# A change to a kernel

A Trainium2 kernel in raw Bass. Each change is traced through the code before it is run; then its result is given, and at the end why.

## The inputs

From the reference program:

~~~python
D_MODEL = 1024
BATCH = 1
SEQ = 512
DEPTH = 2
DEC_BATCH = 8
DEC_SEQ = 8
PAST_LEN = 4096
PAGE_SIZE = 128
N_AB = (DEPTH + 1) // 2
N_C = DEPTH // 2
D_A = D_MODEL // 2
POOL_WINDOWS = (2, 4, 8, 16)
N_POOL_GROUPS = len(POOL_WINDOWS)
POOL_GROUP = D_A // N_POOL_GROUPS
POOL_BUF = max(POOL_WINDOWS) - 1
D_B = D_MODEL // 2
CONV_K = 31
CONV_BUF = CONV_K - 1
D_C = D_MODEL
H_C = 8
CHUNK = 128
D_FF = 2816
FFN_K = 3
FFN_BUF = FFN_K - 1
EPS = 1e-6
kernel_name = "pool_conv_sgu_hybrid_step"
_drawn_inputs = setup_inputs
def setup_inputs(seed: int = 0) -> dict:
    key = jax.random.key(seed)
    ks = jax.random.split(key, 32)
    f32 = jnp.float32
    def nrm(k, shape, scale):
        return jax.random.normal(k, shape, f32) * scale
    return {
        "x_prompt": nrm(ks[0], (BATCH, SEQ, D_MODEL), 1.0),
        "x_sample": nrm(ks[1], (DEC_BATCH, DEC_SEQ, D_MODEL), 1.0),
        "state_pool": nrm(ks[2], (N_AB, DEC_BATCH, POOL_BUF, D_A), 1.0),
        "state_conv": nrm(ks[3], (N_AB, DEC_BATCH, CONV_BUF, D_B), 0.5),
        "state_ffn": nrm(ks[4], (DEPTH, DEC_BATCH, FFN_BUF, 2 * D_FF), 1.0),
        "mix_norm": 1.0 + nrm(ks[5], (DEPTH, D_MODEL), 0.02),
        "w_in_ab": nrm(ks[6], (N_AB, D_MODEL, D_A + 2 * D_B), D_MODEL ** -0.5),
        "pool_w": nrm(ks[7], (N_AB, N_POOL_GROUPS, POOL_GROUP, POOL_GROUP), POOL_GROUP ** -0.5),
        "pool_scale": 0.5 + nrm(ks[8], (N_AB, D_A), 0.05),
        "conv_w": nrm(ks[9], (N_AB, CONV_K, D_B), CONV_K ** -0.5),
        "conv_b": nrm(ks[10], (N_AB, D_B), 0.02),
        "conv_norm_g": 1.0 + nrm(ks[11], (N_AB, D_B), 0.02),
        "conv_norm_b": nrm(ks[12], (N_AB, D_B), 0.02),
        "w_out_ab": nrm(ks[13], (N_AB, D_A + D_B, D_MODEL), (D_A + D_B) ** -0.5),
        "w_in_c": nrm(ks[14], (N_C, D_MODEL, 2 * D_C), D_MODEL ** -0.5),
        "sgu_norm_g": 1.0 + nrm(ks[15], (N_C, D_C), 0.02),
        "sgu_norm_b": nrm(ks[16], (N_C, D_C), 0.02),
        "sgu_w": nrm(ks[17], (N_C, H_C, CHUNK, CHUNK), 0.5 * CHUNK ** -0.5),
        "sgu_bias": 1.0 + nrm(ks[18], (N_C, H_C, CHUNK), 0.1),
        "w_out_c": nrm(ks[19], (N_C, D_C, D_MODEL), D_C ** -0.5),
        "ffn_norm": 1.0 + nrm(ks[20], (DEPTH, D_MODEL), 0.02),
        "w_up": nrm(ks[21], (DEPTH, D_MODEL, 2 * D_FF), D_MODEL ** -0.5),
        "ffn_conv_w": nrm(ks[22], (DEPTH, FFN_K, 2 * D_FF), FFN_K ** -0.5),
        "ffn_conv_b": nrm(ks[23], (DEPTH, 2 * D_FF), 0.02),
        "w_down": nrm(ks[24], (DEPTH, D_FF, D_MODEL), D_FF ** -0.5),
        "final_norm": 1.0 + nrm(ks[25], (D_MODEL,), 0.02),
    }
def setup_inputs(seed=0):
    import zlib
    import numpy as np
    out = dict(_drawn_inputs(seed))
    spreads = {}
    factors = {'conv_b': 3.019,
     'conv_norm_g': 5.11,
     'conv_norm_b': 6.106,
     'sgu_norm_g': 23.207,
     'sgu_norm_b': 23.243,
     'ffn_conv_b': 3.2,
     'final_norm': 22.058,
     'pool_scale': 4.872,
     'ffn_norm': 2.768,
     'sgu_bias': 3.212}
    for name, (base, spread) in spreads.items():
        noise = np.random.default_rng([zlib.crc32(name.encode()), seed]).standard_normal(out[name].shape)
        drawn = base * np.exp(spread * noise) if base else spread * noise
        out[name] = __import__('jax').numpy.asarray(drawn.astype(out[name].dtype))
    for name, factor in factors.items():
        out[name] = (out[name] * factor).astype(out[name].dtype)
    return out
~~~

## The kernel

This version passes the check below. Parts that the changes do not touch are left out, as marked.

~~~python
from contextlib import ExitStack
import concourse.bass as bass
from concourse import mybir
F32 = mybir.dt.float32
F32R = mybir.dt.float32r
ALU = mybir.AluOpType
ACT = mybir.ActivationFunctionType
P = 128
PSUM_BANK = 512
WINDOWS = (2, 4, 8, 16)
def hybrid_trunk(nc, x_prompt, x_sample, state_pool, state_conv, state_ffn, mix_norm, w_in_ab, pool_w,
                 pool_scale, conv_w, conv_b, conv_norm_g, conv_norm_b, w_out_ab, w_in_c, sgu_norm_g,
# ... lines 13 to 15 left out
    _, PR, D = x_prompt.shape
    NS, DS, _ = x_sample.shape
    SM = NS * DS
    T = PR + SM
    HALF = T // 2
    KD = D // P
    DH = D // 2
    KH = DH // P
    DF = w_down.shape[1]
    KF = DF // P
    GROUPS = ((0, 8), (8, 8), (16, KF - 16))
# ... lines 27 to 34 stand in the diff
    EPS = 1e-6
    RT = CH + 1
    U_IN0 = 0
    N_IN0 = 3 * KH
    U_OUT0 = U_IN0 + N_IN0
    U_FFN0 = U_OUT0 + 2 * KD
    N_FFN = 2 * KF + len(GROUPS) * KD
    U_IN1 = U_FFN0 + N_FFN
    U_OUT1 = U_IN1 + 2 * KD
    U_FFN1 = U_OUT1 + KD
    U_FFN = (U_FFN0, U_FFN1)
# ... lines 46 to 53 stand in the diff
    for g, u in zip(POOL_ORDER, POOL_UNIT):
        IN0[u] = g
    assert KH == 4 and not any(u % 4 for u in (U_OUT0, U_FFN0, U_IN1, U_OUT1, U_FFN1, *U_GROUP))
    def tiles_of(u):
        if U_OUT0 <= u < U_FFN0:
            return KH
        for f in U_FFN:
# ... lines 61 to 81 left out
    GL = CB + PR + NS * (CB + DS)
# ... lines 83 to 91 left out
    with ExitStack() as ctx:
        def sb(name, shape, dt=F32):
            return ctx.enter_context(nc.sbuf_tensor(name, shape, dt))
        def sem(name):
            return ctx.enter_context(nc.semaphore(name))
        ctx.enter_context(nc.allow_non_contiguous_dma(reason="small state rows"))
        X = sb("residual", [P, KD, T])
        xh = sb("x_hi", [P, KD, T], F32R)
        xl = sb("x_lo", [P, KD, T], F32R)
        hh = sb("h_hi", [P, KD, T], F32R)
        hl = sb("h_lo", [P, KD, T], F32R)
# ... lines 103 to 106 left out
        state_T = sb("ffn_state_T", [P, 2, NS * FB, 2 * KF])
# ... lines 108 to 110 left out
        sq = sb("squares", [P, 2, T])
        sqacc = sb("squares_sum", [P, T])
        poolw = sb("pool_w_sb", [P, KH, P])
        eps = sb("eps", [P, 1])
        std = sb("std", [P, RT])
# ... lines 116 to 129 left out
        x_rows = cut(0, RT, D)
        conv_o = cut(0, KH, T)
        ag = cut(KH * T, 4, T)
        X1 = RT * D
        par_rows = cut(X1, 6, P)
        pool_rows = cut(X1 + 6 * P, DH)
        conv_rows = cut(X1 + 6 * P + DH, 2, DH)
        pool_tmp = [cut(2 * KH * T, XL), cut(2 * KH * T + XL, XL)]
        D0 = 2 * KH * T + 2 * XL + 2
        d_t = [cut(D0, T), cut(D0 + T, T), sq[:, 0, :], sq[:, 1, :]]
# ... lines 140 to 145 stand in the diff
        out_rows0 = [ag[:, 0, 0:DH], ag[:, 1, 0:DH], pool_tmp[0][:, 0:DH], pool_tmp[1][:, 0:DH]]
        state_rows = cut(XA0 + KH * XL, 2 * NS * FB * 2 * KF // P, P)
        up = cut(0, 2, UL)
        cv = cut(2 * UL, 3, CL)
        F0 = 2 * UL + 3 * CL
        stash = cut(F0, (FB + NS * FB), 2 * KF)
        stash_rows = cut(F0 + (FB + NS * FB) * 2 * KF, 7, P)
        F1 = F0 + (FB + NS * FB) * 2 * KF + 7 * P
        xg = cut(F1, 2, T)
        y_rows = cut(F1 + 2 * T, RT, D)
        V = cut(0, KD, T)
# ... lines 157 to 164 left out
        PS = ctx.enter_context(nc.psum_tensor("psum", [P, 8, PSUM_BANK], F32))
        acc = lambda slot: PS[:, 2 * slot:2 * slot + 2, 0:HALF]
        S0, S1, M0, M1 = 4, 5, 6, 7
        halves = lambda v: v.rearrange("p (a t) -> p a t", a=2)
        smp = lambda v, n=DS: v.rearrange("p (s t) -> p s t", t=n)
        ld_x = [sem(f"ld_x{q}") for q in range(KD // 2)]
        ld_xs, ld_mix = sem("ld_x_samples"), sem("ld_mix_norm")
        ld_p0, ld_par, ld_pw = sem("ld_p0"), sem("ld_par"), sem("ld_pool_w")
        ld_cs, ld_fs, ld_gw, ld_gb = sem("ld_conv_state"), sem("ld_ffn_state"), sem("ld_gate_w"), sem("ld_gate_b")
        raw_ready = [sem("raw_ready0"), sem("raw_ready1")]
        hi_ready, lo_ready, unit_done, acc_free = sem("w_hi_ready"), sem("w_lo_ready"), sem("unit_done"), sem("acc_free")
        const_ready, ident_ready, corr_ready = sem("const_ready"), sem("ident_ready"), sem("corr_ready")
        p0_T, p0_ready, xs_ready, xT = sem("p0_T"), sem("p0_ready"), sem("xs_ready"), sem("x_T")
        setup_T, setup_ready = sem("setup_T"), sem("setup_ready")
        x_ready, xh_ready, xl_ready = sem("x_ready"), sem("xh_ready"), sem("xl_ready")
        sq_ready, sq_added = sem("sq_ready"), sem("sq_added")
        var_mm, std_ready, rinv_ready, diag_ready = sem("var_mm"), sem("std_ready"), sem("rinv_ready"), sem("diag_ready")
        bc_mm, rstd_ready = sem("bc_mm"), sem("rstd_ready")
# ... lines 183 to 194 stand in the diff
        tap0_ready, tap1_ready, tap_ready = sem("tap0_ready"), sem("tap1_ready"), sem("tap_ready")
        silu_ready, h_ready, pad_ready, stash_ready = sem("silu_ready"), sem("h_ready"), sem("pad_ready"), sem("stash_ready")
        stash_T, stash_rows_ready, st_ffn = sem("stash_T"), sem("stash_rows_ready"), sem("st_ffn")
        gw_T, gw_copied, gw_ready = sem("gate_w_T_mm"), sem("gate_w_copied"), sem("gate_w_ready")
        bw_zero, bw_ready = sem("block_w_zero"), sem("block_w_ready")
        vsum = sem("vsum")
        vsq_ready, vsq_added = sem("vsq_ready"), sem("vsq_added")
        vn_ready, va_ready, v_T = sem("vn_ready"), sem("va_ready"), sem("v_T")
        vrow_ready, st_v, z_mm, zb_ready = sem("vrow_ready"), [sem("st_v0"), sem("st_v1")], sem("z_mm"), sem("zb_ready")
        uz_ready = sem("uz_ready")
        y_row_done = sem("y_row_done")
# ... lines 206 to 213 stand in the diff
            return par[:, bass.ds(i + PC[name], 1)]
        @block.sync
        def _(sp):
            def load(slot, u, src, nk):
                if not isinstance(u, int) or u >= 2:
                    sp.wait_ge(lo_ready, u - 1)
                sp.dma_start(w_raw[slot][:, 0:nk * P].rearrange("p (k n) -> p k n", k=nk), src)\
# ... lines 221 to 237 left out
            sp.dma_start(pool_rows[0:NS * PB, :], state_pool.rearrange("l s r d -> (l s r) d")).then_inc(ld_par, 16)
            sp.dma_start(par_rows[0:TAPS * KH, 1, :], conv_w.rearrange("l k (t p) -> (l k t) p", p=P)).then_inc(ld_par, 16)
# ... lines 240 to 283 left out
        def _(pe):
            def products(q, k, r_at, nk, rh, rl, first, final):
                for n, (w, r) in enumerate(((w_hi, rh), (w_hi, rl), (w_lo, rh))):
                    for half in range(2):
                        last = nc.tensor.matmul(PS[:, 2 * (q % 2) + half, 0:HALF], w[q][:, k * P:(k + 1) * P],
                                                r[:, r_at, half * HALF:(half + 1) * HALF],
                                                start=(first and n == 0), stop=(final and n == 2))
                return last
# ... lines 292 to 295 left out
            def unit(q, u, nk, rh, rl, ready=None, base=0, middle=None, r0=0, order=None):
                weights(u)
                order = order or range(nk)
                for at, k in enumerate(order):
                    if ready is not None:
                        pe.wait_ge(ready, base + at + 1)
                    last = products(q, k, r0 + k, nk, rh, rl, at == 0, at == nk - 1)
                    if middle is not None and at == nk // 2:
                        middle()
                last.then_inc(unit_done, 1)
# ... lines 306 to 315 left out
            def row_sums(src, first=True, final=True):
                for r in range(RT):
                    lo = r * P if r < CH else T - P
                    last = nc.tensor.matmul(PS[:, S0, r:r + 1], src[:, lo:lo + P], ones[:, 0:1],
                                            start=(first and r == 0), stop=(final and r == RT - 1),
                                            skip_group_check=True)
                return last
            def spread(r):
                pe.wait_ge(diag_ready, r + 1)
                nc.tensor.matmul(PS[:, M0, 0:PR], ones[:, :], diag[:, 0:CH, :], start=True, stop=True)
                nc.tensor.matmul(PS[:, M1, 0:SM], ones[:, :], diag[:, CH, P - SM:P], start=True, stop=True)\
                    .then_inc(bc_mm, 1)
# ... lines 328 to 340 left out
            def first_products(k):
                for q in range(2):
# ... lines 343 to 345 left out
                    last = products(q, k, k, KD, xh, xl, k == 0, k == KD - 1)
# ... lines 347 to 366 left out
            for c in range(KH):
                last = nc.tensor.transpose(PS[:, S1, c * NS * PB:(c + 1) * NS * PB],
                                           pool_rows[0:NS * PB, c * P:(c + 1) * P], ident[0:NS * PB, 0:NS * PB])
            last.then_inc(setup_T, 1)
            spread(0)
            at = 0
            for b, n in ((1, TAPS * KH), (2, FBLK), (3, FBLK), (4, FBLK), (5, FBLK)):
                last = nc.tensor.transpose(PS[:, S0, at:at + n], par_rows[0:n, b, :], ident[0:n, 0:n])
                at += n
            last.then_inc(setup_T, 1)
            pe.wait_ge(ld_cs, 32)
            pe.wait_ge(rstd_ready, 1)
            pe.wait_ge(p0_ready, 2)
            for b in range(2):
                for c in range(KH):
                    last = nc.tensor.transpose(PS[:, M0 + b, c * 4 * CB:(c + 1) * 4 * CB],
                                               conv_rows[0:4 * CB, b, c * P:(c + 1) * P],
                                               ident[0:4 * CB, 0:4 * CB])
                last.then_inc(setup_T, 1)
            def conv_taps(c):
                pe.wait_ge(glu_ready, 2 * c + 2)
# ... lines 388 to 394 stand in the diff
                    last = nc.tensor.matmul(PS[:, S1, 0:SM], tap_w[:, n, :],
                                            smp(glu[:, c, CB + PR:GL], CB + DS)[:, :, k:k + DS],
                                            start=(n == 0), stop=(n == PE_TAPS - 1))
                last.then_inc(conv_mm, 1)
            def pool_map(n):
                pe.wait_ge(d_ready, n + 1)
                if n == 0:
                    pe.wait_ge(ld_pw, 16)
                    pe.wait_ge(setup_ready, 4)
                else:
                    pe.wait_ge(ya_read, n)
                for half in range(2):
                    last = nc.tensor.matmul(PS[:, M0 + half, 0:HALF], poolw[:, POOL_ORDER[n], :],
                                            d_t[n][:, half * HALF:(half + 1) * HALF], start=True, stop=True)
                last.then_inc(pool_mm, 1)
            def conv_mean(c):
                for half in range(2):
                    last = nc.tensor.matmul(PS[:, M0 + half, 0:HALF], ones[:, :],
                                            conv_o[:, c, half * HALF:(half + 1) * HALF],
                                            start=(c == 0), stop=(c == KH - 1))
                return last
            def in_units(*us):
                for u in us:
# ... lines 418 to 466 stand in the diff
            for c in range(KH):
                last = nc.tensor.transpose(PS[0:SM, M1, c * P:(c + 1) * P], new_glu[:, c, :], ident[:, :])
            last.then_inc(so_T, 1)
            for m in range(1, 6):
                yb_unit(m)
            nb = 2 * NS * FB * 2 * KF // P
            pe.wait_ge(so_rows, 4)
            pe.wait_ge(ld_fs, 16)
            for b in range(nb):
                bank, c = (M0, M1, S1)[b // 4], b % 4
                last = nc.tensor.transpose(PS[:, bank, c * P:(c + 1) * P], state_rows[:, b, :], ident[:, :])
            last.then_inc(fs_T, 1)
# ... lines 479 to 484 left out
            def ffn(layer):
                n = 2 * layer + 1
                r = (2, 5)[layer]
                for g, ((t0, nt), ub) in enumerate(zip(GROUPS, U_GROUP)):
# ... lines 489 to 507 left out
                    if last_group:
# ... lines 509 to 511 left out
                        for b in range(7):
                            n_ = FB * 2 * KF if b == 0 else min(P, (FB + NS * FB) * 2 * KF - at)
                            last = nc.tensor.transpose(PS[0:n_, (M0, M1)[b // 4], (b % 4) * P:(b % 4 + 1) * P],
# ... lines 515 to 572 left out
            for half in range(2):
                last = nc.tensor.matmul(PS[:, S0 + half, 0:HALF], ones[:, :], sq[:, 0, half * HALF:(half + 1) * HALF],
# ... lines 575 to 609 left out
        def _(act):
            act.dma_start(par_rows[0:2 * KD, 0, :], flat(mix_norm)).then_inc(ld_mix, 16)
            act.dma_start(x_rows[0:SM, CH, :], xs_rows).then_inc(ld_xs, 16)
# ... lines 613 to 617 left out
            def split_n(u):
                if u < N_UNITS:
                    split(u % 4, u, u // 2, tiles_of(u))
            def norm_in(n, m, r, gname, gi):
                gain_hi(n, m, gname, gi)
                square(n, m, r)
            def gain_hi(n, m, gname, gi):
                act.wait_ge(*((x_ready, m + 1) if n == 0 else (acc_free, X_FINAL[n] + m + 1)))
                nc.scalar.activation(xh[:, m, :], X[:, m, :], ACT.Identity, bias=0.0,
                                     scale=pcol(gname, gi)).then_inc(xh_ready, 1)
# ... lines 628 to 641 stand in the diff
                act.wait_ge(bc_mm, r + 1)
                nc.scalar.activation(dst[:, 0:PR], PS[:, M0, 0:PR], ACT.Copy)
                nc.scalar.activation(dst[:, PR:T], PS[:, M1, 0:SM], ACT.Copy).then_inc(rstd_ready, 1)
            act.wait_ge(p0_T, 1)
            nc.scalar.activation(par[:, 0:2 * KD], PS[:, 0, 0:2 * KD], ACT.Copy).then_inc(p0_ready, 1)
            act.wait_ge(p0_ready, 1)
            for m in range(KD):
                act.wait_ge(xT, m + 1)
                nc.scalar.activation(X[:, m, PR:T], PS[:, S0 + 2 * (m % 2) + 1, 0:SM], ACT.Copy).then_inc(xs_ready, 1)
# ... lines 651 to 658 left out
            nc.scalar.activation(par[:, 2 * KD:NP0], PS[:, M1, P + 2 * KD:P + NP0], ACT.Copy).then_inc(p0_ready, 1)
            split_n(3)
            act.wait_ge(setup_T, 2)
            nc.scalar.activation(par[:, NP0:NPAR], PS[:, S0, 0:NPAR - NP0], ACT.Copy).then_inc(setup_ready, 1)
            for c in range(KH):
                last = nc.scalar.activation(
                    smp(xa[:, c, PB + PR:XL], PB + DS)[:, :, 0:PB],
                    smp(PS[:, S1, c * NS * PB:(c + 1) * NS * PB], PB), ACT.Copy)
            last.then_inc(setup_ready, 1)
            for b in range(2):
                act.wait_ge(setup_T, 3 + b)
                for c in range(KH):
                    last = nc.scalar.activation(
                        smp(glu[:, c, CB + PR:GL], CB + DS)[:, 4 * b:4 * b + 4, 0:CB],
                        smp(PS[:, M0 + b, c * 4 * CB:(c + 1) * 4 * CB], CB), ACT.Copy)
                last.then_inc(setup_ready, 1)
            def diagonals(c):
                if c:
                    act.wait_ge(conv_mm, c)
                else:
# ... lines 679 to 689 stand in the diff
                nc.scalar.activation(halves(d_t[n]), PS[:, M0:M1 + 1, 0:HALF], ACT.Identity, bias=0.0,
                                     scale=pcol("pool_scale", g)).then_inc(ya_read, 1)
                act.wait_ge(ya_read, n + 1)
                nc.scalar.activation(hh[:, g, :], d_t[n], ACT.Copy).then_inc(ya_hi, 1)
            diagonals(0)
            for u in range(1, N_IN0):
                split_n(u + 3)
                if u == 1:
# ... lines 698 to 719 stand in the diff
                act.dma_start(dst, dst_rows[0:n, :]).then_inc(st_out, 16)
            def conv_square(c):
# ... lines 722 to 745 stand in the diff
                        act.wait_ge(cn_ready, c + 1)
                        nc.scalar.activation(conv_o[:, c, :], conv_o[:, c, :], ACT.Silu, bias=pcol("conv_norm_b", c),
# ... lines 748 to 753 stand in the diff
                    act.wait_ge(so_T, 2)
                    state_rows_out(3, M0, CB, out_rows0[0], conv_prompt[0, 0])
                    state_rows_out(4, M1, SM, out_rows0[1], conv_sample[0, :, CB - DS:CB, :])
                if m == 6:
                    act.wait_ge(fs_T, 1)
                    st = state_T[:, :, :, :].rearrange("p l a b -> p (l a b)")
                    for b, (bank, n) in enumerate(((M0, 4 * P), (M1, 4 * P), (S1, 3 * P))):
# ... lines 761 to 763 left out
            def ffn(layer):
                n = 2 * layer + 1
                r = (2, 5)[layer]
                for g, ((t0, nt), ub) in enumerate(zip(GROUPS, U_GROUP)):
                    u0 = U_FFN[layer] + ub
                    c0 = layer * KF + t0
                    def product_hi(i):
                        act.wait_ge(h_ready, i + (c0 + 1))
                        dst = hh[:, i, :] if isinstance(i, int) else \
# ... lines 773 to 776 left out
                    def step(i, ahead, before=None, start=False):
                        for j in range(2):
# ... lines 779 to 787 left out
                            nc.scalar.activation(cv[:, j, :], up[:, j, 0:CL], ACT.Identity,
                                                 bias=pcol("ffn_conv_b", ti + layer * 2 * KF),
                                                 scale=pcol("ffn_conv_w", ti + layer * FK * 2 * KF)).then_inc(tap0_ready, 1)
# ... lines 791 to 805 left out
                    for m in range(KD):
# ... lines 807 to 820 left out
                        else:
# ... lines 822 to 824 left out
                            nc.scalar.activation(xg[:, m % 2, :], X[:, m, :], ACT.Identity, bias=0.0,
                                                 scale=pcol("final_norm", m)).then_inc(xg_ready, 1)
# ... lines 827 to 829 left out
            def stash_rows_out(layer):
# ... lines 831 to 835 left out
                nc.scalar.activation(sr[:, P:4 * P], PS[:, M0, P:4 * P], ACT.Copy).then_inc(stash_rows_ready, 1)
# ... lines 837 to 847 left out
            def take_y(m):
                act.wait_ge(y_T, m + 1)
                nc.scalar.activation(y_rows[:, 0:CH, m * P:(m + 1) * P],
                                     PS[:, M0, :].rearrange("p (r c) -> p r c", r=CH), ACT.Copy).then_inc(yrow_ready, 1)
                nc.scalar.activation(y_rows[P - SM:P, CH, m * P:(m + 1) * P], PS[P - SM:P, M1, 0:P], ACT.Copy)\
                    .then_inc(yrow_ready, 1)
            ffn(0)
            def v_square(m):
# ... lines 856 to 862 stand in the diff
                nc.scalar.activation(dst, V[:, m, :], ACT.Square).then_inc(vsq_ready, 1)
            split_n(U_IN1 + 3)
            root(3, D)
            take_rstd(3, rstd)
            split_n(U_IN1 + 4)
            act.wait_ge(gw_T, 1)
            act.wait_ge(ld_gb, 16)
            nc.scalar.activation(gate_w_T[:, 0:4, :], PS[:, M0, :].rearrange("p (h i) -> p h i", h=4), ACT.Copy)
            nc.scalar.activation(gate_w_T[:, 4:8, :], PS[:, M1, :].rearrange("p (h i) -> p h i", h=4), ACT.Copy)\
                .then_inc(gw_copied, 1)
            for m in range(2, KD):
                split_n(U_IN1 + m + 3)
                if m == 5:
                    act.wait_ge(gw_ready, 1)
                    act.wait_ge(bw_zero, 1)
                    for s in range(NS):
                        act.dma_start(block_w[s * DS:(s + 1) * DS, :, s * DS:(s + 1) * DS],
                                      gate_w_T[0:DS, :, 0:DS]).then_inc(bw_ready, 16)
            def v_affine(m):
                act.wait_ge(vn_ready, m + 1)
                nc.scalar.activation(V[:, m, :], V[:, m, :], ACT.Identity, bias=pcol("sgu_norm_b", m),
                                     scale=pcol("sgu_norm_g", m)).then_inc(va_ready, 1)
            def v_take(m):
# ... lines 886 to 891 left out
                nc.scalar.activation(v_rows[m % 2][0:SM, CH, :], PS[0:SM, M1, 0:P], ACT.Copy).then_inc(vrow_ready, 1)
                act.wait_ge(vrow_ready, 2 * m + 2)
                act.dma_start(sgu_v_prompt[0, 0, :, m * P:(m + 1) * P], v_rows[m % 2][:, CH - 1, :]).then_inc(st_v[m % 2], 16)
                act.dma_start(sgu_v_sample[0, :, :, m * P:(m + 1) * P].rearrange("s t p -> (s t) p"),
                              v_rows[m % 2][0:SM, CH, :]).then_inc(st_v[m % 2], 16)
# ... lines 897 to 939 left out
        def _(pool):
# ... lines 941 to 954 left out
            def split_n(u):
                if u < N_UNITS:
                    split(u % 4, u, tiles_of(u))
# ... lines 958 to 970 left out
            def windows(n):
                g = POOL_ORDER[n]
                pool.wait_ge(acc_free, U_IN0 + POOL_UNIT[n] + 1)
                if n == 0:
                    pool.wait_ge(corr_ready, sum(WINDOWS) - len(WINDOWS))
                    pool.wait_ge(setup_ready, 4)
                    pool.wait_ge(bc_mm, 1)
                else:
                    pool.wait_ge(d_ready, n)
                nc.gpsimd.tensor_copy(smp(new_x[:, g, :]), smp(xa[:, g, PB + PR:XL], PB + DS)[:, :, PB:])\
                    .then_inc(new_packed, 1)
                src, lo, width = xa[:, g, :], 0, 1
                for level in range(g + 1):
                    dst = pool_tmp[level % 2]
                    lo += width
                    nc.gpsimd.tensor_tensor(dst[:, lo:XL], src[:, lo:XL], src[:, lo - width:XL - width], ALU.add)\
                        .then_inc(win_step, 1)
                    steps[0] += 1
                    pool.wait_ge(win_step, steps[0])
                    src, width = dst, 2 * width
                w = WINDOWS[g]
                c0 = sum(WINDOWS[:g]) - g
                nc.gpsimd.tensor_tensor(src[:, PB:PB + w - 1], src[:, PB:PB + w - 1], corr[:, c0:c0 + w - 1], ALU.mult)\
                    .then_inc(win_step, 1)
                pool.wait_ge(win_step, steps[0] + 1)
                nc.gpsimd.tensor_scalar(src[:, PB:XL], src[:, PB:XL], 1.0 / w, 1.0, ALU.mult, ALU.mult)\
                    .then_inc(win_step, 1)
                steps[0] += 2
                pool.wait_ge(win_step, steps[0])
                nc.gpsimd.tensor_tensor(d_t[n][:, 0:PR], src[:, PB:PB + PR], xa[:, g, PB:PB + PR], ALU.subtract)
                new = lambda v: smp(v[:, PB + PR:XL], PB + DS)[:, :, PB:]
                nc.gpsimd.tensor_tensor(smp(d_t[n][:, PR:T]), new(src), new(xa[:, g, :]), ALU.subtract)\
                    .then_inc(d_ready, 1)
            def pool_lo(n):
                g = POOL_ORDER[n]
# ... lines 1006 to 1023 stand in the diff
            last.then_inc(new_packed, 1)
            for m in range(1, 2 * KD):
                split_n(U_OUT0 + m + 3)
                if m > KD:
                    add_square(1, m - KD)
            pool.wait_ge(st_out, 16 * 4)
            pool.wait_ge(xl_ready, 2 * KD)
            nc.gpsimd.memset(up[:, :, 0:FB], 0.0).then_inc(pads_zero, 1)
            def ffn(layer):
                for g, ((t0, nt), ub) in enumerate(zip(GROUPS, U_GROUP)):
# ... lines 1034 to 1041 left out
                    def step(i, ahead, start=False):
                        for j in range(2):
# ... lines 1044 to 1051 left out
                            dst = stash[:, :, ti:ti + 1] if isinstance(ti, int) else stash[:, :, bass.ds(ti, 1)]
                            nc.gpsimd.tensor_copy(dst[:, 0:FB, :].rearrange("p r o -> p (r o)"), up[:, j, PR:PR + FB])\
                                .then_inc(stash_ready, 1)
                            nc.gpsimd.tensor_copy(
                                dst[:, FB:, :].rearrange("p (s r) o -> p s (r o)", r=FB),
                                smp(up[:, j, FB + PR:UL], FB + DS)[:, :, DS:DS + FB]).then_inc(stash_ready, 1)
                    first = 0
                    if g == 0:
                        for e in range(2):
                            step(e, lambda j: split_n(u0 + 2 * e + j + 3), start=(e == 0))
                        first = 1
# ... lines 1063 to 1113 left out
        def _(dve):
# ... lines 1115 to 1119 left out
            def residual(u, m):
                dve.wait_ge(unit_done, u + 1)
                nc.vector.tensor_tensor(halves(X[:, m, :]), acc(u % 2), halves(X[:, m, :]), ALU.add)\
                    .then_inc(acc_free, 1)
            def factors(r):
# ... lines 1125 to 1127 left out
                if r < 6:
                    for t in range(RT):
                        last = nc.vector.tensor_scalar(diag[:, t, :], ident[:, :], rinv[:, t:t + 1], None, ALU.mult)
                    last.then_inc(diag_ready, 1)
            def scaled(u, dst):
                dve.wait_ge(unit_done, u + 1)
                nc.vector.tensor_tensor(halves(dst), acc(u % 2), halves(rstd[:, :]), ALU.mult).then_inc(acc_free, 1)
# ... lines 1135 to 1143 left out
            for k in range(KD):
                dve.wait_ge(xT, k + 1)
                nc.vector.tensor_copy(X[:, k, 0:PR], PS[:, S0 + 2 * (k % 2), :]).then_inc(x_ready, 1)
# ... lines 1147 to 1150 left out
            dve.wait_ge(rstd_ready, 1)
            def evacuate(u):
                if u in POOL_UNIT:
                    scaled_padded(u % 2, U_IN0 + u, xa[:, IN0[u], :], PB)
                    return
                p = PAIR_UNIT.index(u - u % 2)
                if p >= 2:
                    dve.wait_ge(glu_ready, 2 * p - 2)
                scaled(U_IN0 + u, ag[:, 2 * (p % 2) + u % 2, :])
            def make_glu(c):
                if c == 0:
                    dve.wait_ge(pads_zero, 2)
                    dve.wait_ge(setup_ready, 4)
                a_t, g_t = ag[:, 2 * (c % 2), :], ag[:, 2 * (c % 2) + 1, :]
                dve.wait_ge(sig_ready, c + 1)
                nc.vector.tensor_tensor(glu[:, c, CB:CB + PR], a_t[:, 0:PR], g_t[:, 0:PR], ALU.mult)\
                    .then_inc(glu_ready, 1)
                nc.vector.tensor_tensor(smp(glu[:, c, CB + PR:GL], CB + DS)[:, :, CB:], smp(a_t[:, PR:T]),
                                        smp(g_t[:, PR:T]), ALU.mult).then_inc(glu_ready, 1)
# ... lines 1170 to 1182 stand in the diff
                                                                 op0=ALU.mult, op1=ALU.add)
                        ins.then_inc(conv_step, 1)
                        steps_made[0] += 1
# ... lines 1186 to 1193 stand in the diff
            make_glu(0)
            conv(0, 0)
            evacuate(2)
            conv(0, 1)
# ... lines 1198 to 1237 stand in the diff
                nc.vector.tensor_tensor(conv_o[:, c, :], conv_o[:, c, :], rstd[:, :], ALU.mult).then_inc(cn_ready, 1)
            residual(U_OUT0 + 6, 6)
            for c in range(KH):
                dve.wait_ge(hh_ready, c + 1)
                nc.vector.tensor_tensor(hl[:, KH + c, :], conv_o[:, c, :], hh[:, KH + c, :].bitcast(F32), ALU.subtract)\
                    .then_inc(h_lo_ready, 1)
            residual(U_OUT0 + 7, 7)
            for m in range(KD):
                dve.wait_ge(acc_free, U_OUT0 + m + 1)
                residual(U_OUT0 + KD + m, m)
                x_lo(1, m, "ffn_norm", m)
            def ffn(layer):
                n = 2 * layer + 1
                r = (2, 5)[layer]
                for g, ((t0, nt), ub) in enumerate(zip(GROUPS, U_GROUP)):
                    u0 = U_FFN[layer] + ub
                    c0 = layer * KF + t0
                    def product_lo(i):
# ... lines 1256 to 1262 left out
                        nc.vector.tensor_tensor(smp(lo_[:, PR:T]), smp(cv[:, 2, PR:PR + NS * (FB + DS)], FB + DS)[:, :, FB:],
                                                smp(hi_[:, PR:T].bitcast(F32)), ALU.subtract).then_inc(h_lo_ready, 1)
# ... lines 1265 to 1396 left out
~~~

## The check

Each version is built for the chip and then run in the instruction-level simulator with its race detector on. The run must end, and the outputs must be finite and agree with the reference within bounds. A version can fail by a data race, a semaphore race, a deadlock, NaN or inf, wrong values, a read of memory that it has not written, or a refusal by the build. The simulator fills memory that was never written with NaN and refuses most reads of bytes that still belong to an earlier tile.

## Change 1, to the kernel above

~~~diff
--- before.py
+++ after.py
@@ -27,8 +27,8 @@
     PB = state_pool.shape[2]
     CB = state_conv.shape[2]
     TAPS = CB + 1
-    PE_TAPS = 7
-    V_TAPS = TAPS - PE_TAPS
+    PE_TAPS, G_TAPS = 6, 5
+    V_TAPS = TAPS - PE_TAPS - G_TAPS
     FB = state_ffn.shape[2]
     FK = FB + 1
     CH = PR // P
@@ -46,8 +46,8 @@
     N_UNITS = U_FFN1 + N_FFN
     U_GROUP = [sum(2 * n + KD for _, n in GROUPS[:g]) for g in range(len(GROUPS))]
     POOL_ORDER = tuple(reversed(range(KH)))
-    PAIR_UNIT = (0, 2, 4, 8)
-    POOL_UNIT = (6, 7, 10, 11)
+    PAIR_UNIT = (0, 2, 6, 10)
+    POOL_UNIT = (4, 5, 8, 9)
     IN0 = [None] * N_IN0
     for c, u in enumerate(PAIR_UNIT):
         IN0[u], IN0[u + 1] = KH + c, 2 * KH + c
@@ -140,6 +140,8 @@
         XA0 = X1 + 6 * P + 3 * DH
         xa = cut(XA0, KH, XL)
         glu = cut(XA0 + KH * XL, KH, GL)
+        g_conv = [conv_o[:, 1, :], conv_o[:, 2, :], ag[:, 0, :], ag[:, 1, :]]
+        g_prod = [state_T.rearrange("p l a b -> p (l a b)")[:, q * T:(q + 1) * T] for q in range(2)]
         tap_w = cut(XA0 + KH * XL + KH * GL, PE_TAPS, P)
         new_x = sqacc[:, 0:KH * SM].rearrange("p (a b) -> p a b", a=KH)
         new_glu = sqacc[:, KH * SM:2 * KH * SM].rearrange("p (a b) -> p a b", a=KH)
@@ -183,12 +185,13 @@
         sig_ready, glu_ready = sem("sig_ready"), sem("glu_ready")
         conv_step, pads_zero = sem("conv_step"), sem("pads_zero")
         tap_w_ready, conv_mm, conv_whole = sem("tap_w_ready"), sem("conv_mm"), sem("conv_whole")
+        tap_product, pool_tap, pe_added = sem("tap_product"), sem("pool_tap"), sem("pe_added")
         new_packed = sem("new_packed")
         win_step, d_ready = sem("win_step"), sem("d_ready")
         pool_mm, hh_ready, h_lo_ready = sem("pool_mm"), sem("hh_ready"), sem("h_lo_ready")
         ya_read, ya_hi, ya_ready = sem("ya_read"), sem("ya_hi"), sem("ya_ready")
         mean_mm, cent_ready = sem("mean_mm"), sem("cent_ready")
-        csq_ready, csq_used = sem("csq_ready"), sem("csq_used")
+        csq_ready, csq_added = sem("csq_ready"), sem("csq_added")
         cn_ready, cs_ready = sem("cn_ready"), sem("cs_ready")
         so_T, so_rows, st_out = sem("state_out_T"), sem("state_out_rows"), sem("st_out")
         fs_T, fs_ready = sem("ffn_state_T_mm"), sem("ffn_state_ready")
@@ -206,8 +209,6 @@
         xg_ready, y_T, yrow_ready, y_scaled, st_y = sem("xg_ready"), sem("y_T"), sem("yrow_ready"), sem("y_scaled"), sem("st_y")
         st_state = sem("st_state")
         block = ctx.enter_context(nc.Block())
-        def sums(r):
-            return r if r < 2 else r - 1
         def pcol(name, i):
             if isinstance(i, int):
                 return par[:, PC[name] + i:PC[name] + i + 1]
@@ -388,7 +389,7 @@
                 if c:
                     pe.wait_ge(conv_whole, c)
                 for n in range(PE_TAPS):
-                    k = V_TAPS + n
+                    k = TAPS - PE_TAPS + n
                     pe.wait_ge(tap_w_ready, PE_TAPS * c + n + 1)
                     nc.tensor.matmul(PS[:, S0, 0:PR], tap_w[:, n, :], glu[:, c, k:k + PR],
                                      start=(n == 0), stop=(n == PE_TAPS - 1))
@@ -418,49 +419,46 @@
                     unit(u % 4, U_IN0 + u, KD, xh, xl)
             in_units(2, 3)
             conv_taps(0)
-            in_units(4, 5, 6, 7)
+            in_units(4, 5, 6)
             conv_taps(1)
-            in_units(8, 9)
+            in_units(7, 8)
             pool_map(0)
+            in_units(9)
+            pool_map(1)
+            in_units(10, 11)
             conv_taps(2)
-            in_units(10)
-            pool_map(1)
-            in_units(11)
             pool_map(2)
-            conv_taps(3)
             pool_map(3)
-            pe.wait_ge(ya_read, KH)
+            def ya_unit(m):
+                unit(m % 4, U_OUT0 + m, KH, hh, hl, ya_ready if m == 0 else None, 0, order=POOL_ORDER)
+            ya_unit(0)
             for c in range(KH - 1):
                 pe.wait_ge(conv_whole, c + 1)
                 conv_mean(c)
-            def ya_unit(m):
-                unit(m % 4, U_OUT0 + m, KH, hh, hl, ya_ready if m == 0 else None, 0, order=POOL_ORDER)
-            ya_unit(0)
-            ya_unit(1)
+            conv_taps(KH - 1)
+            for m in range(1, 4):
+                ya_unit(m)
             pe.wait_ge(conv_whole, KH)
             conv_mean(KH - 1).then_inc(mean_mm, 1)
-            ya_unit(2)
-            ya_unit(3)
-            for c in range(KH):
-                pe.wait_ge(csq_ready, c + 1)
-                row_sums(sq[:, c % 2, :], first=(c == 0), final=(c == KH - 1)).then_inc(csq_used, 1)
+            ya_unit(4)
+            pe.wait_ge(csq_added, KH - 1)
+            row_sums(d_t[0]).then_inc(var_mm, 1)
+            ya_unit(5)
             pe.wait_ge(cent_ready, KH)
+            spread(1)
+            ya_unit(6)
+            pe.wait_ge(rstd_ready, 2)
             for g in range(KH):
                 nc.tensor.transpose(PS[0:PB, M0, g * P:(g + 1) * P], xa[:, g, PR:PR + PB], ident[:, :])
             pe.wait_ge(new_packed, KH)
             for g in range(KH):
                 last = nc.tensor.transpose(PS[0:SM, M1, g * P:(g + 1) * P], new_x[:, g, :], ident[:, :])
             last.then_inc(so_T, 1)
-            ya_unit(4)
-            ya_unit(5)
-            pe.wait_ge(so_rows, 2)
-            spread(1)
-            ya_unit(6)
             ya_unit(7)
             def yb_unit(m):
                 unit(m % 4, U_OUT0 + KD + m, KH, hh, hl, h_lo_ready if m == 0 else None, 0, r0=KH)
             yb_unit(0)
-            pe.wait_ge(rstd_ready, 2)
+            pe.wait_ge(so_rows, 2)
             for c in range(KH):
                 nc.tensor.transpose(PS[0:CB, M0, c * P:(c + 1) * P], glu[:, c, PR:PR + CB], ident[:, :])
             pe.wait_ge(new_packed, KH + 1)
@@ -628,14 +626,14 @@
             def square(n, m, r):
                 if m == 0:
                     if r:
-                        act.wait_ge(var_mm, sums(r))
+                        act.wait_ge(var_mm, r)
                         act.wait_ge(bc_mm, r)
                 elif m >= 3:
                     act.wait_ge(sq_added, (KD - 1) * n + m - 2)
                 dst = sqacc[:, :] if m == 0 else sq[:, m % 2, :]
                 nc.scalar.activation(dst, X[:, m, :], ACT.Square).then_inc(sq_ready, 1)
             def root(r, width):
-                act.wait_ge(var_mm, sums(r + 1))
+                act.wait_ge(var_mm, r + 1)
                 nc.scalar.activation(std[:, :], PS[:, S0, 0:RT], ACT.Sqrt, bias=eps[:, 0:1],
                                      scale=1.0 / width).then_inc(std_ready, 1)
             def take_rstd(r, dst):
@@ -679,11 +677,24 @@
                     act.wait_ge(setup_ready, 1)
                 for n in range(PE_TAPS):
                     nc.scalar.activation(tap_w[:, n, :], ident[:, :], ACT.Copy,
-                                         scale=pcol("conv_w", (V_TAPS + n) * KH + c)).then_inc(tap_w_ready, 1)
+                                         scale=pcol("conv_w", (TAPS - PE_TAPS + n) * KH + c)).then_inc(tap_w_ready, 1)
             def sigmoid(p):
                 act.wait_ge(acc_free, PAIR_UNIT[p] + 2)
                 gate_t = ag[:, 2 * (p % 2) + 1, :]
                 nc.scalar.activation(gate_t, gate_t, ACT.Sigmoid).then_inc(sig_ready, 1)
+            def products(c):
+                act.wait_ge(glu_ready, 2 * c + 2)
+                act.wait_ge(setup_ready, 4)
+                for k in range(G_TAPS):
+                    n = c * (G_TAPS - 1) + k - 1
+                    dst = g_conv[c] if k == 0 else g_prod[n % 2]
+                    if k and n >= 2:
+                        act.wait_ge(pool_tap, n - 1)
+                    for o, win in ((dst[:, 0:PR], glu[:, c, k:k + PR]),
+                                   (smp(dst[:, PR:T]), smp(glu[:, c, CB + PR:GL], CB + DS)[:, :, k:k + DS])):
+                        last = nc.scalar.activation(o, win, ACT.Identity, bias=pcol("conv_b", c) if k == 0 else 0.0,
+                                                    scale=pcol("conv_w", k * KH + c))
+                    last.then_inc(tap_product, 1)
             def pool_hi(n):
                 g = POOL_ORDER[n]
                 act.wait_ge(pool_mm, n + 1)
@@ -698,22 +709,26 @@
                     sigmoid(0)
                 if u == 3:
                     sigmoid(1)
+                    products(0)
                 if u == 4:
                     diagonals(1)
                 if u == 5:
+                    products(1)
+                if u == 7:
                     sigmoid(2)
                 if u == 8:
                     diagonals(2)
                 if u == 9:
-                    sigmoid(3)
+                    products(2)
+                    pool_hi(0)
                 if u == 10:
-                    pool_hi(0)
-                    diagonals(3)
-                if u == 11:
                     pool_hi(1)
+            sigmoid(3)
+            split_n(U_OUT0 + 3)
+            diagonals(3)
             pool_hi(2)
-            split_n(U_OUT0 + 3)
             pool_hi(3)
+            products(3)
             def state_rows_out(first, bank, n, dst_rows, dst):
                 nc.scalar.activation(dst_rows[0:n, :], PS[0:n, bank, :], ACT.Copy).then_inc(so_rows, 1)
                 act.wait_ge(so_rows, first)
@@ -722,24 +737,14 @@
                 act.wait_ge(cent_ready, c + 1)
                 if c == 0:
                     act.wait_ge(ya_ready, KH)
-                if c >= 2:
-                    act.wait_ge(csq_used, c - 1)
-                nc.scalar.activation(sq[:, c % 2, :], conv_o[:, c, :], ACT.Square).then_inc(csq_ready, 1)
+                nc.scalar.activation(d_t[c], conv_o[:, c, :], ACT.Square).then_inc(csq_ready, 1)
             for m in range(1, KD):
                 split_n(U_OUT0 + m + 3)
-                if m == 2:
-                    conv_square(0)
-                    conv_square(1)
-                if m == 3:
-                    conv_square(2)
-                    conv_square(3)
                 if m == 4:
-                    act.wait_ge(csq_used, KH)
-                    nc.scalar.activation(std[:, :], PS[:, S0, 0:RT], ACT.Sqrt, bias=eps[:, 0:1],
-                                         scale=1.0 / DH).then_inc(std_ready, 1)
-                    act.wait_ge(so_T, 1)
-                    state_rows_out(1, M0, PB, out_rows0[2], pool_prompt[0, 0])
-                    state_rows_out(2, M1, SM, out_rows0[3], pool_sample[0, :, PB - DS:PB, :])
+                    for c in range(KH):
+                        conv_square(c)
+                if m == 5:
+                    root(1, DH)
                 if m == 6:
                     take_rstd(1, rstd)
                     for c in range(KH):
@@ -748,6 +753,10 @@
                                              scale=pcol("conv_norm_g", c)).then_inc(cs_ready, 1)
                         act.wait_ge(cs_ready, c + 1)
                         nc.scalar.activation(hh[:, KH + c, :], conv_o[:, c, :], ACT.Copy).then_inc(hh_ready, 1)
+                if m == 7:
+                    act.wait_ge(so_T, 1)
+                    state_rows_out(1, M0, PB, out_rows0[2], pool_prompt[0, 0])
+                    state_rows_out(2, M1, SM, out_rows0[3], pool_sample[0, :, PB - DS:PB, :])
             for m in range(KD):
                 split_n(U_OUT0 + KD + m + 3)
                 if m == 0:
@@ -856,7 +865,7 @@
                 act.wait_ge(cent_ready, KH + m + 1)
                 if m == 0:
                     act.wait_ge(bc_mm, 4)
-                    act.wait_ge(var_mm, sums(4))
+                    act.wait_ge(var_mm, 4)
                 elif m >= 3:
                     act.wait_ge(vsq_added, m - 2)
                 dst = sqacc[:, :] if m == 0 else sq[:, m % 2, :]
@@ -1006,18 +1015,35 @@
                 pool.wait_ge(ya_hi, n + 1)
                 nc.gpsimd.tensor_tensor(hl[:, g, :], d_t[n], hh[:, g, :].bitcast(F32), ALU.subtract)\
                     .then_inc(ya_ready, 1)
+            def conv(c):
+                for k in range(1, G_TAPS):
+                    n = c * (G_TAPS - 1) + k - 1
+                    pool.wait_ge(tap_product, G_TAPS * c + k + 1)
+                    if n:
+                        pool.wait_ge(pool_tap, n)
+                    nc.gpsimd.tensor_tensor(g_conv[c], g_conv[c], g_prod[n % 2], ALU.add)\
+                        .then_inc(pool_tap, 1)
             for u in range(N_IN0):
                 split_n(u + 3)
+                if u == 3:
+                    conv(0)
+                if u == 5:
+                    windows(0)
+                if u == 6:
+                    windows(1)
                 if u == 7:
-                    windows(0)
-                if u == 8:
-                    windows(1)
-            windows(2)
+                    conv(1)
+                if u == 9:
+                    conv(2)
+                if u == 10:
+                    windows(2)
             windows(3)
-            for n in range(3):
-                pool_lo(n)
+            pool_lo(0)
+            pool_lo(1)
             split_n(U_OUT0 + 3)
+            pool_lo(2)
             pool_lo(3)
+            conv(3)
             pool.wait_ge(glu_ready, 2 * KH)
             for c in range(KH):
                 last = nc.gpsimd.tensor_copy(smp(new_glu[:, c, :]), smp(glu[:, c, CB + PR:GL], CB + DS)[:, :, CB:])
@@ -1170,13 +1196,15 @@
             steps_made = [0]
             def conv(c, third):
                 dve.wait_ge(glu_ready, 2 * c + 2)
-                for k in range(third * V_TAPS // 3, (third + 1) * V_TAPS // 3):
+                if c and third == 0:
+                    dve.wait_ge(conv_whole, min(c, 2))
+                for k in range(G_TAPS + third * V_TAPS // 3, G_TAPS + (third + 1) * V_TAPS // 3):
                     w = pcol("conv_w", k * KH + c)
                     sides = ((conv_o[:, c, 0:PR], glu[:, c, k:k + PR]),
                              (smp(conv_o[:, c, PR:T]), smp(glu[:, c, CB + PR:GL], CB + DS)[:, :, k:k + DS]))
                     for o, win in sides:
-                        if k == 0:
-                            ins = nc.vector.tensor_scalar(o, win, w, pcol("conv_b", c), ALU.mult, ALU.add)
+                        if k == G_TAPS:
+                            ins = nc.vector.tensor_scalar(o, win, w, None, ALU.mult)
                         else:
                             dve.wait_ge(conv_step, steps_made[0] - 1)
                             ins = nc.vector.scalar_tensor_tensor(out=o, in0=win, scalar=w, in1=o,
@@ -1186,8 +1214,13 @@
             def combine(c):
                 dve.wait_ge(conv_mm, c + 1)
                 dve.wait_ge(conv_step, 2 * V_TAPS * (c + 1))
-                nc.vector.tensor_tensor(conv_o[:, c, 0:PR], PS[:, S0, 0:PR], conv_o[:, c, 0:PR], ALU.add)
+                nc.vector.tensor_tensor(conv_o[:, c, 0:PR], PS[:, S0, 0:PR], conv_o[:, c, 0:PR], ALU.add)\
+                    .then_inc(pe_added, 1)
                 nc.vector.tensor_tensor(conv_o[:, c, PR:T], PS[:, S1, 0:SM], conv_o[:, c, PR:T], ALU.add)\
+                    .then_inc(pe_added, 1)
+                dve.wait_ge(pool_tap, (G_TAPS - 1) * (c + 1))
+                dve.wait_ge(pe_added, 2 * c + 2)
+                nc.vector.tensor_tensor(conv_o[:, c, :], conv_o[:, c, :], g_conv[c], ALU.add)\
                     .then_inc(conv_whole, 1)
             evacuate(0)
             evacuate(1)
@@ -1198,40 +1231,45 @@
             evacuate(3)
             make_glu(1)
             conv(0, 2)
-            conv(1, 0)
             evacuate(4)
             combine(0)
+            conv(1, 0)
+            evacuate(5)
             conv(1, 1)
-            evacuate(5)
+            evacuate(6)
             conv(1, 2)
-            evacuate(6)
+            evacuate(7)
+            combine(1)
             make_glu(2)
             conv(2, 0)
-            evacuate(7)
-            combine(1)
+            evacuate(8)
             conv(2, 1)
-            evacuate(8)
+            evacuate(9)
             conv(2, 2)
-            evacuate(9)
+            evacuate(10)
+            evacuate(11)
             make_glu(3)
             conv(3, 0)
-            evacuate(10)
             combine(2)
+            residual(U_OUT0, 0)
             conv(3, 1)
-            evacuate(11)
+            residual(U_OUT0 + 1, 1)
             conv(3, 2)
             combine(3)
-            residual(U_OUT0, 0)
-            residual(U_OUT0 + 1, 1)
+            residual(U_OUT0 + 2, 2)
             dve.wait_ge(mean_mm, 1)
             for c in range(KH):
                 nc.vector.scalar_tensor_tensor(out=halves(conv_o[:, c, :]), in0=PS[:, M0:M1 + 1, 0:HALF],
                                                scalar=-1.0 / DH, in1=halves(conv_o[:, c, :]), op0=ALU.mult,
                                                op1=ALU.add).then_inc(cent_ready, 1)
-            residual(U_OUT0 + 2, 2)
             residual(U_OUT0 + 3, 3)
+            for c in (0, 2):
+                dve.wait_ge(csq_ready, c + 2)
+                nc.vector.tensor_tensor(d_t[c], d_t[c], d_t[c + 1], ALU.add).then_inc(csq_added, 1)
+            dve.wait_ge(csq_added, 2)
+            nc.vector.tensor_tensor(d_t[0], d_t[0], d_t[2], ALU.add).then_inc(csq_added, 1)
+            residual(U_OUT0 + 4, 4)
             factors(1)
-            residual(U_OUT0 + 4, 4)
             residual(U_OUT0 + 5, 5)
             dve.wait_ge(rstd_ready, 2)
             for c in range(KH):
~~~

### Trace

1. The diff, hunk by hunk.
- Constants: `PE_TAPS` 7→6, new `G_TAPS` 5; `V_TAPS` shrinks by 4.
- `PAIR_UNIT` (0,2,6,10), `POOL_UNIT` (4,5,8,9): unit order, `ag` slots.
- New views: `g_conv` (over `conv_o[:,1]`, `conv_o[:,2]`, `ag[:,0]`, `ag[:,1]`), `g_prod` (over `state_T`).
- New semaphores `tap_product`, `pool_tap`, `pe_added`; `csq_used` becomes `csq_added`; `sums` removed.
- PE: tap index; reorder of `conv_taps`, `pool_map`, `conv_mean`, `spread(1)`, transposes on S0, S1, M0, M1; `pe.wait_ge(ya_read, KH)` removed; `row_sums(d_t[0])` increments `var_mm`.
- ACT: `var_mm` waits use `r`; new `products`; reorder; squares into `d_t[c]`; `root(1, DH)`; state rows at `m == 7`.
- Pool: new `conv`; reorder of `windows`, `pool_lo`.
- DVE: `conv` starts at tap 5; `combine` adds `g_conv`; sums of `d_t`; reorder.

2. Counts. The `state_conv` shape gives CB = 30, so TAPS = 31, V_TAPS = 20, PR = 512, SM = 64, T = 576, KH = 4. ACT takes taps 0–4 with the bias on tap 0. DVE ranges are 5..10, 11..17, 18..24, and PE takes 25..30. DVE makes 2·20 = 40 `conv_step` increments per channel, matching `2 * V_TAPS * (c + 1)`. Every tap is counted once.

3. Space and operands. `g_prod` needs 2·576 = 1152 floats, and `state_T` has 2·16·44 = 1408. `tap_w` shrinks. The Pool adds touch SBUF only. The `products` form (Identity, pointer scale, pointer or immediate bias) has SBUF operands. `state_T.rearrange` is called on the handle, without the `[:, :, :, :]` used at `m == 6`; the Trainium skill does not say whether the builder accepts this, so it stays a small open risk.

4. `var_mm`. Before, round 1 went through `csq_used`, hence `sums`. Now `row_sums(d_t[0])` gives the second increment, `root(1)` waits for 2, and later rounds wait for `r + 1`. These counts agree. S0 is free for that write: `combine(3)` reads S0, then `cent_ready`, `csq_ready` and `csq_added` 3 follow in a chain.

5. `g_conv[0]` = `conv_o[:,1]`, `g_conv[1]` = `conv_o[:,2]`. DVE `conv(1,0)` overwrites `conv_o[:,1]` after `conv_whole` ≥ 1, the read in `combine(0)`. `conv(2,0)` waits for `conv_whole` ≥ 2. `x_rows` lies over the same bytes; `products(0)` waits for `glu_ready` 2, which follows units that consumed the transposed X. Both aliases are ordered.

6. `g_conv[2]` = `ag[:,0]`, `g_conv[3]` = `ag[:,1]`. Pair 2 (units 6, 7) uses slots 0 and 1, pair 3 (units 10, 11) slots 2 and 3. `products(2)` waits for `glu_ready` 6, the end of `make_glu(2)`, which is the last reader of slots 0 and 1. `evacuate(10)` waits for `glu_ready` 4. Does `out_rows0[0]`/`[1]` (the same slots) clash? It is written after `so_T` 2, far behind `conv_whole` 4. The waits cover it.

7. `g_prod`. c = 0: n = 0, 1, 2, 3; n = 2 waits for `pool_tap` 1 (add n = 0, same slot), n = 3 waits for 2. Pool k = 1 waits for `tap_product` 2, which covers the k = 0 write. c = 3, k = 4: n = 15 waits for `pool_tap` 14, Pool waits for `tap_product` 20, and `combine(3)` waits for 16. The Pool chain is ordered by `pool.wait_ge(pool_tap, n)`.

8. M0 and M1: the removed `pe.wait_ge(ya_read, KH)`. `pool_map(3)` writes M0, M1; ACT `pool_hi(3)` reads `PS[:, M0:M1 + 1, 0:HALF]` and increments `ya_read` to 4. Is `conv_mean(0)` ordered after that read? `ya_unit(0)` now precedes it and waits for `ya_ready` 1..4. `ya_ready` 4 comes from `pool_lo(3)`, which waits for `ya_hi` 4, which follows `act.wait_ge(ya_read, 4)`. The chain replaces the removed line.

9. Later users of M0, M1. The centring reads after `mean_mm`; `spread(1)` follows `cent_ready` 4; the pool transposes wait for `rstd_ready` 2; the glu transposes wait for `so_rows` 2. S0/S1: `conv_taps(3)` waits for `conv_whole` 3. `pool_tmp` as `out_rows0[2..3]` is written after `so_T` 1, behind `d_ready` 4. `d_t[c]` squares follow `ya_ready` 4.

10. Can the queues block? The bodies of `split` and `weights` are left out; printed lines show `load(u)` waiting for `lo_ready` ≥ u−1, and slot u % 4 cannot be refilled until unit u−4 is done.
- ACT `products(0)` follows `split_n(6)`; Pool `conv(0)` follows its own `split_n(6)`. `combine(0)` comes after `evacuate(4)`; PE `conv_taps(0)` precedes unit 4. All proceed.
- ACT `products(1)` sits at u = 5, after `split_n(8)`. Its k = 3 (n = 6) waits for `pool_tap` 5, the first add of Pool `conv(1)`. Pool runs `conv(1)` at u = 7, after `split_n(8)`, `windows(0)`, `split_n(9)`, `windows(1)` and `split_n(10)`.
- ACT cannot issue `split_n(9)` until `products(1)` ends.

11. Does Pool `split_n(9)` or `split_n(10)` need ACT's split of unit 9? The semaphores are `hi_ready` and `lo_ready`; ACT calls `split(u % 4, u, u // 2, …)` with a raw-slot count, Pool calls `split(u % 4, u, …)`. Elsewhere in the printed code a low part is the source minus the high part and waits for it (`pool_lo` waits for `ya_hi`, `hl` waits for `hh_ready`). The weight split's own lines are left out, so this dependence is not read directly.

12. A path from the printed lines: `w_raw` has two `raw_ready` semaphores, one per slot, and `load(u)` is released by `lo_ready` ≥ u−1 alone. Load 11 overwrites the raw slot of unit 9 once `lo_ready` reaches 10, with no `hi_ready` wait printed before the DMA. For that to be safe against ACT's read of the raw slot, the low split of unit 9 must come after ACT's high split of unit 9. The printed load therefore implies that Pool `split_n(9)` waits on ACT `split_n(9)`.

13. The cycle: ACT `products(1)` waits for `pool_tap` 5; Pool reaches `conv(1)` only after `split_n(9)`; that split needs `hi_ready` for unit 9; ACT issues it only after `products(1)`. The c = 0 pairing (both u = 3) and c = 2 pairing (both u = 9) avoid this; c = 1 pairs ACT u = 5 with Pool u = 7. `d_ready`, `acc_free` and the DVE queue offer no way round, since `pool_tap` has one producer.

14. Remaining order. `products(2)` and Pool `conv(2)` share u = 9; `pool_hi(0)` follows with `d_ready` 1 met. `products(3)` and `conv(3)` both follow `split_n(U_OUT0 + 3)`, and PE `ya_unit(0)` needs `pool_lo(3)`, which precedes `conv(3)`.

15. Weighing. Counts, aliases and PSUM banks close on printed waits. The ACT–Pool cycle at `products(1)` does not depend on timing and should stop every schedule; its one link through the unprinted split is inferred from the load wait. The `rearrange` form is a lesser risk at build. The forecast is a deadlock with ACT at `pool_tap` ≥ 5 and Pool in the split of unit 9.

Verdict before the run: it deadlocks (chance of passing: 6 in 100).

### Result

The version deadlocked.

~~~text
DeadlockException: Deadlock detected!
simulate(): machine quiescent with 10 timeline(s) still parked — deadlock:
  Core 0: PL waits for ACT, ACT waits for PL.
  The program has branches, so an instruction said to be still to come may never run.
  Core 0: PL is stuck at I-9410 (TensorTensor, kernel.py:962): w_hi_ready (Sem115) is 9 and must be >= 10. ACT I-7564 (Activation, kernel.py:615) would add 1, but comes 5 instructions after I-7557, where ACT is stuck; 146 more instructions would add to it.
  Core 0: ACT is stuck at I-7557 (Activation, kernel.py:695): pool_tap (Sem147) is 4 and must be >= 5. PL I-9430 (TensorTensor, kernel.py:1024) would add 1, but comes 12 instructions after I-9410, where PL is stuck; 11 more instructions would add to it.
  Core 0: DVE is stuck at I-11019 (EventSemaphore, just before kernel.py:1223): pool_tap (Sem147) is 4 and must be >= 8. PL I-9430 (TensorTensor, kernel.py:1024) would add 1, but comes 12 instructions after I-9410, where PL is stuck; 11 more instructions would add to it.
  Core 0: SP is stuck at I-96 (DMACopy, kernel.py:221): w_lo_ready (Sem116) is 9 and must be >= 10. PL I-9410 (TensorTensor, kernel.py:962) would a
~~~

## Trying a fix

Step 13 found this cycle: ACT stands in `products(1)` with `pool_tap` 4 of 5, and PL in its low split with `w_hi_ready` 9 of 10. DVE's `pool_tap` 8 and SP's `w_lo_ready` 10 only follow; the SP line is cut. Both sides of channel 1 need the same `u`.

~~~diff
--- before.py
+++ after.py
@@ -713,7 +713,6 @@
                 if u == 4:
                     diagonals(1)
-                if u == 5:
+                if u == 7:
                     products(1)
-                if u == 7:
                     sigmoid(2)
                 if u == 8:
~~~

At `u == 7` ACT has issued its splits through unit 10 before `products(1)`, so Pool can reach `conv(1)`. Splits 9 and 10 likely need units 5 and 6 done, which precede `combine(1)` in the DVE order. `sigmoid(2)` needs `acc_free` 8 from `evacuate(7)`, also ahead of `combine(1)`. Counts and memory users stay the same. The risk left is a race or a blocked wait later in the reordered round, hidden so far by this deadlock. Chance of passing: 85 in 100.

The patched version passed the check.

The run confirms that ACT's `products(1)` at `u == 7` ends the deadlock and that no other fault shows in the simulator; the patched version was not run on a chip. This cures the fault: every wait and tap stays. It gives up the earlier place of `products(1)`, which is now queued behind ACT's splits 9 and 10. "need the same `u`" is too strong: Pool's `conv(1)` may not follow a split that ACT queues behind `products(1)`, but it may stand somewhat earlier. ACT's split of unit 10 needs its load, which waits for `lo_ready` 9, so Pool's split of unit 8 has to stay ahead of `conv(1)`. By the printed `load`, Pool's `u == 5` would still do against ACT's `u == 7`; this was not run. The forecast's needs of splits 9 and 10 were guessed at left-out lines.

## Why change 1 failed

The deciding rule comes from the code and the message: each engine blocks at an unmet wait, and each missing increment lies behind the other engine's wait. The Pool split and its wait stood in the original kernel, where ACT had no `products` and no wait on `pool_tap`.

A chip would hang too (not run): the Trainium skill, "Debugging Trainium Hangs", lists unsatisfiable semaphore waits as a cause of hangs.

The trace in hindsight. Step 13 decided it, from the wait for `pool_tap` 5 counted in step 10; both hold. The lines of the split are left out, so steps 11 and 12 inferred Pool's wait on ACT's high split from printed lines around it, and the message confirms it. Step 10's claim on refilling slot u % 4 rested on left-out lines. The step 3 doubt on `state_T.rearrange` is settled: the kernel built, and the patched version keeps that line. No second fault was named; the patched version passed with the aliases and bank orderings of steps 4 to 9, with `products(1)` later on ACT.

To carry over. When a change adds a producer-consumer exchange between two engines that already hand work to each other in a per-unit loop, list both queues side by side. Check that each new increment is issued before that engine's next wait on work the other engine has queued behind the new wait.
